# A change to a kernel

A Trainium2 kernel in Tile. Each change is traced through the code before it is run; then its result is given, and at the end why.

## The inputs

From the reference program:

~~~python
D_MODEL = 1024
BATCH = 1
SEQ = 2048
DEPTH = 1
GRID_W = 64
CTX_LEN = 256
MIX_WIDTH = D_MODEL
RG_WIDTH = MIX_WIDTH // 2
RG_BLOCKS = 8
RG_BLOCK = RG_WIDTH // RG_BLOCKS
RG_C = 8.0
CONV_W = 4
CONV_PAD_L = (CONV_W - 1) // 2
CONV_PAD_R = CONV_W - 1 - CONV_PAD_L
HG_WIDTH = MIX_WIDTH - RG_WIDTH
HG_HEAD = 128
HG_HEADS = HG_WIDTH // HG_HEAD
HG_CHUNK = 64
IN_SIZES = (RG_WIDTH, RG_WIDTH, HG_WIDTH, HG_WIDTH, HG_WIDTH, HG_WIDTH, HG_WIDTH)
N_IN = sum(IN_SIZES)
N_GROUPS = 4
EXPERTS_PER_GROUP = 8
N_EXPERTS = N_GROUPS * EXPERTS_PER_GROUP
TOP_K = 2
D_EXPERT = D_MODEL // 2
MOE_BLOCK = 256
ALPHA = (2.0 * DEPTH) ** 0.25
BETA = (8.0 * DEPTH) ** -0.25
LN_EPS = 1e-6
kernel_name = "hymba_rglru_hgrn2_hmoe_deepnorm_prefix"
~~~

The reference program's inputs, by name, type and shape:

~~~text
x: float32 [1, 2048, 1024]
c: float32 [1, 1024]
ctx: float32 [1, 256, 1024]
c_ctx: float32 [1024]
ada_w: float32 [1, 1024, 6144]
ada_b: float32 [1, 6144]
w_in: float32 [1, 1024, 3584]
rg_conv_w: float32 [1, 4, 512]
rg_conv_b: float32 [1, 512]
rg_gate_w: float32 [1, 2, 2, 8, 64, 64]
rg_gate_b: float32 [1, 2, 2, 512]
rg_lambda: float32 [1, 2, 512]
hg_lb_logits: float32 [2, 2, 512]
hg_norm_g: float32 [1, 512]
w_out: float32 [1, 1024, 1024]
ln1_g: float32 [1, 1024]
ln1_b: float32 [1, 1024]
router_g_w: float32 [1, 1024, 4]
router_g_b: float32 [1, 4]
router_e_w: float32 [1, 1024, 32]
router_e_b: float32 [1, 32]
exp_w1: float32 [1, 32, 1024, 512]
exp_w3: float32 [1, 32, 1024, 512]
exp_w2: float32 [1, 32, 512, 1024]
ln2_g: float32 [1, 1024]
ln2_b: float32 [1, 1024]
~~~

## The kernel

This version passes the check below. Parts that the changes do not touch are left out, as marked.

~~~python
from contextlib import ExitStack
import concourse.bass as bass
import concourse.tile as tile
from concourse import mybir
from concourse._compat import with_exitstack
from concourse.masks import make_identity
F32 = mybir.dt.float32
F32R = mybir.dt.float32r
I32 = mybir.dt.int32
U8 = mybir.dt.uint8
U32 = mybir.dt.uint32
AF = mybir.ActivationFunctionType
ALU = mybir.AluOpType
AX = mybir.AxisListType
PSUM = bass.MemoryType.PSUM
DRAM = bass.MemoryType.DRAM
D = 1024
L = 2048
LC = 256
W = 768
PASSES = ((256, 0), (0, 512), (0, 1280))
SPILL = 1280
KC = 8
NTILE = L // 128
ALPHA = 2.0 ** 0.25
EPS = 1e-6
FAR = -3.0e38
ASTAT = (1, 3, 5, 7, 9, 11, 13)
DADD = (3, 7, 11, 15)
LAG = 1
ROWS = [288] + [224] * 4 + [176] * 3 + [160] * 2 + [144] * 4 + [128] * 6 + [112] * 2 + [96] + [80] * 9
NOV = 30
PAST = 136
# ... lines 34 to 40 stand in the diff
    300fale 000lfae 500aelf 600leaf 100lfae 400alfe 200fale 101lefa 200alfe 220ealf 311ealf 311fale 310flae
    510aelf 610lefa 111lfae 500alfe 111fale 411lefa 210alfe 210ealf 311ealf 311fale 310flae 510aefl 610lefa
    111lfae 500alfe 211fale 412lefa 200alfe 210ealf 311ealf 311fale 310flae 510aelf 610lefa 102lfae 500lfae
    211fale 411lefa 210alfe 210ealf 311ealf 610eafl 211elaf 101lfea 301lfae 501elfa 420aefl 000efal 101lfea
    520lfea 510leaf 311elfa 501flae 300flae 601afel 610eafl 211elaf 101ealf 301lfae 501elfa 210aelf 300flea
    501lfea 520lfea 510leaf 311elaf 501flae 300flae 601elaf 610eafl 211elaf 601ealf 301lfae 501elaf 210aefl
    300feal 101lfea 520lfea 510afel 311elaf 601flae 300flae 601afel 610eafl 211elaf 101ealf 302lfae 501elfa
    200aefl 401efal 100lfea 520lfea 510leaf 311elaf 501flae 300flae 201afel 111fale 301ealf 100leaf 211alef
    501efla 200afle 401ealf 211afel 120afle 201efal 211aefl 010alfe 111fale 301ealf 111leaf 410alef 511fela
    200afle 411ealf 220lfae 220afle 601efal 211aefl 010alfe 111fale 300ealf 111leaf 211alef 511fela 200afle
    411ealf 211lfea 220afle 601efal 202aefl 010alfe 111fale 301ealf 110leaf 211fael 511fela 200alfe 411ealf
    120lfae 220afle 601efal 211aefl 010alfe 311fale 301flae 501afel 311flae 301eafl 304efal 300feal 310aelf
""".split()
RGX, RGG, HQ, HFF, HFB, HI, HG = (512 * i for i in range(7))
def cut(ap, off, dims):
    return bass.AP(tensor=ap.tensor, offset=ap.offset + off, ap=[list(ap.ap[0])] + [[s, n] for s, n in dims])
def rev(ap):
    (s, n) = ap.ap[-1]
    return bass.AP(tensor=ap.tensor, offset=ap.offset + s * (n - 1), ap=[list(ap.ap[0]), [-s, n]])
@with_exitstack
def hymba_kernel(ctx, tc, xT, ctxT, x, small, rows, ada_w, w_in, gate_w, w_out, router_w, w1, w3, w2, out):
    nc = tc.nc
    dve, act, pe, pool, sp = nc.vector, nc.scalar, nc.tensor, nc.gpsimd, nc.sync
    dram = ctx.enter_context(tc.tile_pool(name="dram", bufs=1, space=DRAM))
    modD = dram.tile([1, 4096], F32, name="modD")
    woD = dram.tile([D, D], F32, name="woD")
    oD = dram.tile([L, 512], F32, name="oD")
    hgD = dram.tile([512, L], F32, name="hgD")
    rgD = dram.tile([512, L], F32, name="rgD")
    qbD = dram.tile([4, 128, SPILL], F32, name="qbD")
    ubD = dram.tile([4, 128, SPILL], F32, name="ubD")
    sbD = dram.tile([4, 128, SPILL], F32, name="sbD")
    rsD = dram.tile([4, 2, 128, 4, W], F32, name="rsD")
    u2D = dram.tile([L + PAST, D], F32, name="u2D")
    accD = dram.tile([L + PAST, D], F32, name="accD")
    idxD = dram.tile([32 * LE, 2], I32, name="idxD")
    otD = dram.tile([1, 2 * (NOV + 2)], I32, name="otD")
    const = ctx.enter_context(tc.tile_pool(name="const", bufs=1))
    early = ctx.enter_context(ExitStack())
    big = ctx.enter_context(ExitStack())
    upool = early.enter_context(tc.tile_pool(name="upool", bufs=1))
    fk = early.enter_context(tc.tile_pool(name="fk", bufs=1))
    tmp = big.enter_context(tc.tile_pool(name="tmp", bufs=2))
    ca = big.enter_context(tc.tile_pool(name="ca", bufs=1))
    heads = ctx.enter_context(ExitStack())
    hgp = heads.enter_context(tc.tile_pool(name="hgp", bufs=1, side="right"))
    ident = const.tile([128, 128], F32, name="ident")
    make_identity(nc, ident)
    sm = ca.tile([128, 108], F32, name="sm")
    sp.dma_start(sm, small)
    cT = sm[:, 0:16].rearrange("p (k v) -> p k v", v=2)
    adab = sm[:, 16:32]
    convw = sm[:, 32:48].rearrange("p (t w) -> p t w", w=4)
    convb = sm[:, 48:52]
    gateb = sm[:, 52:68].rearrange("p (d g t) -> p d g t", d=2, g=2)
    lam = sm[:, 68:76].rearrange("p (d t) -> p d t", d=2)
    lbl = sm[:, 76:92].rearrange("p (l d h) -> p l d h", l=2, d=2)
    normg = sm[:, 92:96]
    psT = ctx.enter_context(tc.tile_pool(name="psT", bufs=2, space=PSUM))
    psP = early.enter_context(tc.tile_pool(name="psP", bufs=3, space=PSUM))
    psA = early.enter_context(tc.tile_pool(name="psA", bufs=2, space=PSUM))
    psO = early.enter_context(tc.tile_pool(name="psO", bufs=1, space=PSUM))
    start = ctx.enter_context(ExitStack())
    start.enter_context(tc.manual_schedule())
    lbc = ca.tile([128, 2, 4], F32, name="lbc")
    omlb = ca.tile([128, 2, 4], F32, name="omlb")
    rate = ca.tile([128, 2, 4], F32, name="rate")
    nrate = ca.tile([128, 2, 4], F32, name="nrate")
    sil = ca.tile([128, KC, 2], F32, name="sil")
# ... lines 110 to 197 left out
    def unit_fetch(c0):
        raw = upool.tile([128, KC, 128], F32, name="wr", tag="wr", bufs=NWR)
        sp.dma_start(raw, w_in[c0 // 128])
        return raw
    def unit_split(raw):
        hi = upool.tile([128, KC, 128], F32R, name="wh", tag="wh", bufs=2)
        lo = upool.tile([128, KC, 128], F32R, name="wl", tag="wl", bufs=2)
        split(hi, lo, raw)
        return hi, lo
    def split(hi, lo, raw, eng=dve):
        act.copy(hi, raw)
        eng.tensor_sub(lo, raw, hi.bitcast(F32))
    BLOCKS = [[(0, 256), (256, 512)], [(0, 384), (384, 384)], [(0, 384), (384, 384)]]
# ... lines 211 to 214 left out
    def fetch_u(p, bi, k, n, pl, tag, bufs):
        q0, x0 = PASSES[p]
        b0, bn = BLOCKS[p][bi]
        src = xT[:, x0 + b0 - q0:x0 + b0 - q0 + bn] if b0 >= q0 else ctxT[:, b0:b0 + bn]
        t = pl.tile([128, n, bn], F32, name="ur", tag=tag, bufs=bufs)
# ... lines 220 to 229 left out
    def mod_sum(n0, also=()):
        pr = psP.tile([128, 512], F32, name="pr", tag="pp")[:2, :]
        for k in range(0, KC, 2):
            aw = mod_fetch(n0, k)
            for kk in range(2):
                pe.matmul(pr, sil[:, k + kk, :], aw[:, kk, :], start=k + kk == 0, stop=k + kk == KC - 1)
# ... lines 236 to 276 left out
    def build_u(p, bi, raws):
        q0, x0 = PASSES[p]
        b0, bn = BLOCKS[p][bi]
        v = 0 if b0 >= q0 else 1
        def fetch(m):
            while len(raws) < min(m, KC):
# ... lines 283 to 285 left out
        uh = upool.tile([128, KC, bn], F32R, name="uh", tag=f"uh{bi}")
        ul = upool.tile([128, KC, bn], F32R, name="ul", tag=f"ul{bi}")
        u[p, bi] = uh, ul
        for k in range(KC):
            pool.tensor_scalar(raws[k], raws[k], sc1[k // 4][:, k % 4, v:v + 1], sh1[k // 4][:, k % 4, v:v + 1], op0=ALU.mult, op1=ALU.add)
            split(uh[:, k, :], ul[:, k, :], raws[k])
            fetch(k + 1 + NUR)
            yield
    def proj(w, u, n, between, mid=3):
        (wh, wl), (uh, ul) = w, u
        ps = psP.tile([128, 512], F32, name="pp", tag="pp")[:, :n]
        for k in range(KC):
            pe.matmul(ps, wh[:, k, :], uh[:, k, :], start=k == 0, stop=False)
            pe.matmul(ps, wh[:, k, :], ul[:, k, :], start=False, stop=False)
            pe.matmul(ps, wl[:, k, :], uh[:, k, :], start=False, stop=k == KC - 1)
# ... lines 301 to 303 left out
    def gated(nh):
# ... lines 305 to 307 left out
        for k in range(KC):
            raw = tmp.tile([128, 512], F32, name="wog", tag="mraw", bufs=1)
            sp.dma_start(raw, w_out[128 * k:128 * k + 128, s])
            yield
            pool.tensor_mul(raw, raw, g)
            pool.dma_start(woD[128 * k:128 * k + 128, s], raw)
            yield
    def mods():
        for g in range(8):
            acc = tmp.tile([128, 512], F32, name="macc", tag="macc", bufs=1)
            for k in range(KC):
                raw = tmp.tile([128, 512], F32, name="mraw", tag="mraw", bufs=1)
                sp.dma_start(raw, ada_w[128 * k:128 * k + 128, 2048 + 512 * g:2560 + 512 * g])
                yield
                if k == 0:
                    pool.tensor_scalar(acc, raw, sil[:, k, 0:1], None, op0=ALU.mult)
                else:
                    pool.tensor_scalar(raw, raw, sil[:, k, 0:1], None, op0=ALU.mult)
                    pool.tensor_add(acc, acc, raw)
                yield
            r = fk.tile([1, 512], F32, name="mr", tag="ev", bufs=3)
            sp.dma_start(r, rows[0:1, 512 * g:512 * g + 512])
            yield
            ps = psT.tile([128, 512], F32, name="pmr", tag="pt")
            pe.matmul(ps[0:1, :], ones[:, 0:1], acc, start=True, stop=True)
            dve.tensor_add(r, ps[0:1, :], r)
            sp.dma_start(modD[:, 512 * g:512 * g + 512], r)
            if g < 2:
                yield from gated(g)
    S = ca.tile([128, 4, 2, 128], F32, name="S")
    pool.memset(S, 0.0)
    fbs = ca.tile([128, 4, SPILL // 128], F32, name="fbs")
    class Head:
        def __init__(self, h, p):
            self.h, self.p = h, p
            self.F = fk.tile([128, 2, W], F32, name="F", tag="F", bufs=2)
            self.K = fk.tile([128, 2, W], F32, name="K", tag="K", bufs=2)
        def forget(self, d):
            F, K, h, dd = self.F, self.K, self.h, 1 - d
            def evac(ps, b0, bn):
                act.activation(F[:, d, b0:b0 + bn], ps, AF.Sigmoid)
                act.activation(K[:, d, b0:b0 + bn], ps, AF.Sigmoid, scale=-1.0)
                s = slice(b0, b0 + bn)
                dve.tensor_scalar(F[:, d, s], F[:, d, s], omlb[:, dd, h:h + 1], lbc[:, dd, h:h + 1], op0=ALU.mult, op1=ALU.add)
                dve.tensor_scalar(K[:, d, s], K[:, d, s], omlb[:, dd, h:h + 1], None, op0=ALU.mult)
            return evac
        def query(self, ps, b0, bn):
            if b0 == XBLOCKS[self.p][0][0]:
                self.q = hgp.tile([128, W], F32, name="q", tag="q")
            q = self.q[:, b0:b0 + bn]
            act.activation(q, ps, AF.Sigmoid)
            dve.tensor_mul(q, q, ps)
        def value(self, ps, b0, bn):
            if b0 == 0:
                self.vT = hgp.tile([128, W], F32, name="vT", tag="vT")
            act.copy(self.vT[:, b0:b0 + bn], ps)
        def turn_value(self):
            self.v = hgp.tile([128, NCH, 128], F32, name="v", tag="v", bufs=2)
            for c0 in (0, 3):
                pt = psT.tile([128, 4, 128], F32, name="pt", tag="pt")
                for c in range(3):
                    pe.transpose(pt[:, c, :], self.vT[:, 128 * (c0 + c):128 * (c0 + c) + 128], ident)
                act.copy(self.v[:, c0:c0 + 3, :], pt[:, :3, :])
        def gate(self, ps, b0, bn):
            q0, x0 = PASSES[self.p]
            g = fk.tile([128, 512], F32, name="hgt", tag="ev", bufs=3)[:, :bn]
# ... lines 374 to 380 stand in the diff
            c_x = q0 // 128
            nx = n - c_x
            groups = GROUPS[p]
            A = hgp.tile([128, n, 128], F32, name="A", tag="A")
            q = self.q
            k0 = hgp.tile([128, T], F32, name="k0", tag="km", bufs=3)
            dve.tensor_add(k0[:, q0:], K[:, 0, q0:], K[:, 1, q0:])
            Q = hgp.tile([128, 2, T], F32, name="Q", tag="Q")
            dve.tensor_tensor(Q[:, :, q0:], q[:, None, q0:].to_broadcast([128, 2, T - q0]), F[:, :, q0:], op=ALU.mult)
            yield
            for c0, m in groups:
                pa = psA.tile([128, 4, 128], F32, name="pa", tag="pa")
                for c in range(m):
                    s = slice(128 * (c0 + c), 128 * (c0 + c) + 128)
                    pe.matmul(pa[:, c, :], k0[:, s], q[:, s], start=True, stop=True)
                dve.tensor_tensor(A[:, c0:c0 + m, :], pa[:, :m, :], ident[:, None, :].to_broadcast([128, m, 128]), op=ALU.mult)
            for lv in range(7):
                b = 1 << lv
                nb = T // b
                xb = q0 // b
                km = hgp.tile([128, T], F32, name="km", tag="km", bufs=3)
                act.copy(cut(km, q0, [(2 * b, (nb - xb) // 2), (1, b)]), cut(K, T + q0, [(2 * b, (nb - xb) // 2), (1, b)]))
                act.copy(cut(km, q0 + b, [(2 * b, (nb - xb) // 2), (1, b)]), cut(K, q0 + b, [(2 * b, (nb - xb) // 2), (1, b)]))
                ka = cut(K, b, [(T - b, 2), (2 * b, nb // 2), (1, b)])
                dve.tensor_tensor(ka, ka, cut(F, 0, [(nb + 1, 2), (2, nb // 2), (0, b)]), op=ALU.mult)
                F2 = hgp.tile([128, 2, nb // 2], F32, name="F2", tag="F2" if lv % 2 == 0 else "F4")
                dve.tensor_tensor(F2, cut(F, 0, [(nb, 2), (2, nb // 2)]), cut(F, 1, [(nb, 2), (2, nb // 2)]), op=ALU.mult)
                yield
                for c0, m in groups:
                    pa = psA.tile([128, 4, 128], F32, name="pa", tag="pa")
                    for c in range(m):
                        s = 128 * (c0 + c)
                        pe.matmul(pa[:, c, :], km[:, s:s + 128], cut(Q, s, [(2 * b, 64 // b), (T + b, 2), (1, b)]), start=True, stop=True)
                    dve.copy_predicated(A[:, c0:c0 + m, :], masks[:, None, lv, :].to_broadcast([128, m, 128]), pa[:, :m, :])
                qa = cut(Q, q0, [(T + b, 2), (2 * b, (nb - xb) // 2), (1, b)])
                dve.tensor_tensor(qa, qa, cut(F, xb + 1, [(nb - 1, 2), (2, (nb - xb) // 2), (0, b)]), op=ALU.mult)
                F = F2
                if lv == 1:
                    self.turn_value()
            v = self.v
            if p < 2:
                sp.dma_start(qbD[h][:, x0:x0 + 128 * nx], Q[:, 0, q0:])
                dve.tensor_copy(fbs[:, h, x0 // 128:x0 // 128 + nx], F[:, 0, c_x:])
            Uf = hgp.tile([128, n, 128], F32, name="Uf", tag="km", bufs=3)
            Ub = hgp.tile([128, n, 128], F32, name="Ub", tag="km", bufs=3)
            for c0 in range(0, n, 2):
                pt = psT.tile([128, 2, 2, 128], F32, name="ptk", tag="pt")
                for d in range(2):
                    for c in range(2):
                        pe.transpose(pt[:, d, c, :], K[:, d, 128 * (c0 + c):128 * (c0 + c) + 128], ident)
                kT = fk.tile([128, 2, 2, 128], F32, name="kT", tag="ev", bufs=3)
                act.copy(kT, pt)
                yield
                pu = psT.tile([128, 2, 2, 128], F32, name="pu", tag="pt")
                for d in range(2):
                    for c in range(2):
                        pe.matmul(pu[:, d, c, :], kT[:, d, c, :], v[:, c0 + c, :], start=True, stop=True)
                act.copy(Ub[:, c0:c0 + 2, :], pu[:, 0])
                act.copy(Uf[:, c0:c0 + 2, :], pu[:, 1])
            S0 = [tmp.tile([128, 128], F32, name="S0", tag=f"S0{d}", bufs=1) for d in range(2)]
            keep = [hgp.tile([128, n, 128], F32, name="keep", tag=f"keep{d}") for d in range(2)]
            def chain(d, U, order):
                dve.tensor_copy(S0[d], S[:, h, d, :])
                st, cur = {}, S0[d]
                for c in order:
                    st[c] = cur
# ... lines 447 to 465 left out
            for c0, m in groups:
# ... lines 467 to 476 left out
                t0 = x0 + 128 * c0 - q0
                act.dma_start(oD[t0:t0 + 128 * m, 128 * h:128 * h + 128].rearrange("(c p) v -> p c v", p=128), o[:, :m, :])
# ... lines 479 to 494 left out
    class Lru:
        def __init__(self, t, p):
            self.t, self.p = t, p
        def conv(self, ps, b0, bn):
            t = self.t
            if b0 == 0:
# ... lines 501 to 504 left out
            xc = self.xc[:, b0:b0 + bn]
            row = 64 if b0 >= PASSES[self.p][0] else bn
# ... lines 507 to 515 left out
        def gates(self, b0, bn):
            t = self.t
            s = slice(b0, b0 + bn)
            for d in range(2):
                for g, dst in ((0, self.a(d)[:, s]), (1, self.u(d)[:, s])):
                    pg = psP.tile([128, 512], F32, name="pg", tag="pp")[:, :bn]
# ... lines 522 to 551 left out
        def gelu_in(self, ps, b0, bn):
            act.copy(self.st[:, 3, b0:b0 + bn], ps)
# ... lines 554 to 556 left out
        def back(self, a, u, hg=None, t0=None):
# ... lines 558 to 562 left out
            if hg is not None:
                dve.tensor_add(hb, hb, hg[0])
                dve.tensor_mul(hb, hb, hg[1])
                pool.dma_start(rgD[128 * t:128 * t + 128, t0:t0 + n], hb)
# ... lines 567 to 579 left out
            yield
            self.back(all4[:, 0, :n0], all4[:, 1, :n0], (all4[:, 2, :n0], all4[:, 3, :n0]), PASSES[0][1])
    slots = []
    def add(p, c0, blocks, evac, then=None):
        for i, (b0, bn) in enumerate(blocks):
            slots.append((p, c0, 0 if b0 == 0 else 1, b0, bn, evac, then if i == len(blocks) - 1 else None))
    scans, todo = [], []
    def plan(i, p):
        hd, lr = [], []
        c = 128 * i
        def head():
            if not hd:
                hd.append(Head(i, p))
            return hd[0]
        def lru():
            if not lr:
                lr.append(Lru(i, p))
            return lr[0]
        def start_scan():
            scans.append(head())
        def conv(ps, b0, bn):
            lru().conv(ps, b0, bn)
            todo.append(lambda: lru().gates(b0, bn))
        def middle():
            todo.append(lambda: lru().steps())
        def finish():
            todo.append(lambda: lru().gelu())
            todo.append(lambda: lru().close())
        def hgrn():
            add(p, HFF + c, BLOCKS[p], lambda ps, b0, bn: head().forget(1)(ps, b0, bn))
            add(p, HFB + c, BLOCKS[p], lambda ps, b0, bn: head().forget(0)(ps, b0, bn))
            add(p, HQ + c, XBLOCKS[p], lambda ps, b0, bn: head().query(ps, b0, bn))
            add(p, HI + c, BLOCKS[p], lambda ps, b0, bn: head().value(ps, b0, bn), start_scan)
        def rglru():
            add(p, RGX + c, BLOCKS[p], conv, middle)
            add(p, RGG + c, XBLOCKS[p], lambda ps, b0, bn: lru().gelu_in(ps, b0, bn), finish)
        def outgate():
            add(p, HG + c, XBLOCKS[p], lambda ps, b0, bn: head().gate(ps, b0, bn))
        return hgrn, rglru, outgate
    for p in range(3):
        parts = [plan(i, p) for i in range(4)]
        for hgrn, rglru, outgate in parts:
            hgrn()
            rglru()
            if p < 2:
                outgate()
        if p == 2:
            for part in parts:
                part[2]()
    for si in range(len(slots), 3, -1):
        a, b, c, d = slots[si - 4:si]
        turn = si == len(slots) or slots[si][0] != d[0] or (si - 4 > 0 and slots[si - 5][0] != a[0])
        if turn and [x[2] for x in (a, b, c, d)] == [0, 1, 0, 1]:
            slots[si - 4:si] = [a, c, b, d]
    units = []
    for sl in slots:
        if sl[:2] not in units:
            units.append(sl[:2])
    uses = [units.index(sl[:2]) for sl in slots]
    last_use = {n: si for si, n in enumerate(uses)}
    last_block = {}
    for si, sl in enumerate(slots):
        last_block[sl[0], sl[2]] = si
    wo = []
    def wo_places(parts):
        for n, tag in parts:
            hi, lo = (upool.tile([128, n, D], F32R, name="wo" + x, tag=tag % x, bufs=2 if n == 1 else 1) for x in "hl")
# ... lines 647 to 668 stand in the diff
        fill = []
        state = dict(scan=None)
        def split_to(m):
            while len(ws) < min(m, len(units)):
                ws.append(unit_split(raws[len(ws)]))
                fetch_to(len(ws) + NWR)
        def fetch_to(m):
            while len(raws) < min(m, len(units)):
                raws.append(unit_fetch(units[len(raws)][1]))
        def later():
            if todo:
                f = todo.pop(0)
                if callable(f):
                    f = f()
                if f is not None and next(f, 0) != 0:
                    todo.insert(0, f)
        def step():
            if state["scan"] is None and scans:
                state["scan"] = scans.pop(0).run()
            if state["scan"] is not None and next(state["scan"], 0) == 0:
                state["scan"] = None
        def filler(n=1):
            for _ in range(n):
                if fill and next(fill[0], 0) == 0:
                    fill.pop(0)
        done = []
        fetch_to(1 + NWR)
        for _ in build_u(0, 0, u00):
            pass
        for _ in build_u(0, 1, u01):
            pass
        mod, tables = mods(), init_tables()
        for si, (p, c0, bi, b0, bn, evac, then) in enumerate(slots):
            if si == 3:
                level_masks()
            n = uses[si]
            while fill and (p, bi) in [x for x, g in done if g in fill]:
                filler()
            split_to(n + 1)
            mid, now, after = (int(v) for v in TURNS[si][:3])
            def advance(m):
                for _ in range(m):
                    step()
            ps = proj(ws[n], u[p, bi], bn, lambda: advance(now), mid)
            fresh = []
            if p < 2:
                if last_block[p, 0] - 2 == si:
                    ahead = build_u(p + 1, 0, [])
                    next(ahead)
                if last_block[p, bi] == si:
# ... lines 719 to 725 stand in the diff
                if ch == 'e':
                    evac(ps, b0, bn)
                elif ch == 'f':
                    filler()
                elif ch == 'a':
                    advance(after)
                else:
                    later()
            filler(3)
            if then is not None:
                then()
            if p == 2 and last_block[p, bi] == si:
                wo_places([((3, "u%s0"), (1, "w%s")), ((4, "u%s1"),)][bi])
                if bi == 0:
                    fresh.append(wo_split())
            elif si < 5:
                next(tables, 0)
            elif not fill:
                next(mod, 0)
                if si % MODS[p] == 0:
                    next(mod, 0)
            filler()
            fill += fresh
            if si - len(slots) in EXTRA:
                later()
        for _ in mod:
            pass
        while state["scan"] is not None or scans or todo or fill:
            step()
            later()
            filler()
    project()
    start.close()
    heads.close()
    def rows_to(pl, name, lo, n=D, src=None):
        t = pl.tile([128, n], F32, name=name)
        act.dma_start(t, (rows if src is None else src)[0:1, lo:lo + n].to_broadcast([128, n]))
        return t
    def rstd_of(pl, var, n, scale, eng=dve):
        r = pl.tile([128, n], F32, name="rstd")
        eng.tensor_scalar(r, var, scale, EPS, op0=ALU.mult, op1=ALU.add)
        pool.tensor_tensor(r, r, nhalf[:, :n], op=ALU.pow)
        return r
    with ExitStack() as st:
        fl = st.enter_context(tc.tile_pool(name="fl", bufs=3, side="right"))
        big.close()
        fc = st.enter_context(tc.tile_pool(name="fc", bufs=1))
        fp = st.enter_context(tc.tile_pool(name="fp", bufs=2))
        fs = st.enter_context(tc.tile_pool(name="fs", bufs=2))
        st.enter_context(tc.manual_schedule())
        fk4 = [fk.tile([128, 2 * W], F32, name=n, tag=t, bufs=2) for n, t in (("sq", "F"), ("l1g", "K"), ("l1b", "F"), ("l2g", "K"))]
        l1g, l1b, l2g = (t[:, :D] for t in fk4[1:])
        l2b = fc.tile([128, D], F32, name="l2b")
        sc2 = fp.tile([128, D], F32, name="fu")
        rw = fk4[3][:, D:D + 40 * KC].rearrange("p (k e) -> p k e", e=40)
        rb = fc.tile([128, 40], F32, name="rb")
        def constants():
            pool.memset(rb[:, 4:8], FAR)
            pool.memset(rw[:, :, 4:8], 0.0)
            for t, src, lo in ((l1g, rows, 4096), (l1b, rows, 4096 + D), (l2g, modD, 2 * D), (l2b, modD, D), (rb[:, 0:4], rows, 4096 + 4 * D), (rb[:, 8:40], rows, 4100 + 4 * D)):
                n = t.shape[-1]
                sp.dma_start(t, src[0:1, lo:lo + n].to_broadcast([128, n]))
            rk = router_w.rearrange("(k p) e -> p k e", p=128)
            sp.dma_start(rw[:, :, 0:4], rk[:, :, 0:4])
            sp.dma_start(rw[:, :, 8:40], rk[:, :, 4:36])
        M, Y, U, E = {}, {}, {}, {}
        scattered = []
        spacer = fc.tile([1, 1], F32, name="spacer")
        def loads(i):
# ... lines 795 to 804 left out
            sp.dma_start(d["hg"], hgD[:, r0:r0 + 128].rearrange("(h p) t -> p h t", p=128))
            d["m"] = fl.tile([128, KC, 128], F32, name="fm", bufs=3)
            sp.dma_start(d["m"][:, 0:4, :], rgD[:, r0:r0 + 128].rearrange("(h p) t -> p h t", p=128))
            d["x"] = fp.tile([128, D], F32, name="fx", bufs=4)
# ... lines 809 to 820 left out
        def head_stat(i):
# ... lines 822 to 824 left out
            sq = fk4[0][:, D:D + 128]
# ... lines 826 to 832 left out
        def mixed(i):
# ... lines 834 to 838 left out
            mh = fp.tile([128, KC, 128], F32R, name="mh")
            ml = fp.tile([128, KC, 128], F32R, name="ml")
            act.copy(mh, d["m"])
            d["s"] = mh, ml
        def mixed_low(i):
# ... lines 844 to 846 left out
            d["r"] = fp.tile([128, D], F32, name="fr")
            d["bs"] = fs.tile([128, 2, 6], F32, name="bs")
        def outproj(i, nh, between):
# ... lines 850 to 852 left out
            ps = psP.tile([128, 512], F32, name="py", tag="pp")
            for k in range(KC):
                pe.matmul(ps, mh[:, k, :], wo[k][0][:, s], start=k == 0, stop=False)
                pe.matmul(ps, ml[:, k, :], wo[k][0][:, s], start=False, stop=False)
                pe.matmul(ps, mh[:, k, :], wo[k][1][:, s], start=False, stop=k == KC - 1)
# ... lines 858 to 873 left out
        def affine(i):
            r = M.pop(i)["r"]
            u2 = U[i] = fp.tile([128, D], F32, name="fu")
# ... lines 877 to 886 left out
        def turn_u(i):
            u2 = U.pop(i)
            uT = fp.tile([128, KC, 128], F32, name="uT", bufs=1)
# ... lines 890 to 895 left out
        def logits(i, k):
            if k == 0:
                E[i] = psA.tile([128, 40], F32, name="pl", tag="pa")
            pe.matmul(E[i], U[i][:, k, :], rw[:, k, :], start=k == 0, stop=k == KC - 1)
# ... lines 900 to 941 left out
            yield
            dve.reciprocal(wt[:, 0:1], c[:, 5:6])
            yield
            dve.tensor_scalar(wt[:, 1:2], wt[:, 0:1], c[:, 4:5], None, op0=ALU.mult)
        def count(i):
            ee, ho, both = E.pop(i)
            pc = psA.tile([128, 2, 32], F32, name="pc", tag="pa")
            pe.matmul(pc[:, 0, :], tri, both, start=True, stop=True)
            pe.matmul(pc[:, 1, :], ones, both, start=True, stop=True)
            E[i] = ee, ho, pc
        def place(i):
            ee, ho, pc = E.pop(i)
            pos = fs.tile([128, 32], F32, name="pos")
            dve.tensor_add(pos, pc[:, 0, :], base)
            dve.tensor_add(base, base, pc[:, 1, :])
            dve.tensor_tensor(ho, ho, pos[:, None, :].to_broadcast([128, 2, 32]), op=ALU.mult)
            sl = fs.tile([128, 2], F32, name="sl")
            dve.tensor_reduce(sl, ho, axis=AX.X, op=ALU.add)
            dve.scalar_tensor_tensor(dest[:, i, :], ee, float(LE), sl, op0=ALU.mult, op1=ALU.add)
            for k in range(2):
                pool.memset(spacer, 0.0)
                sc = pool.indirect_dma_start(out=idxD, out_offset=bass.IndirectOffsetOnAxis(ap=dest[:, i, k:k + 1], axis=0),
                                        in_=tok[:, i, k, :], in_offset=None)
                for other in scattered:
                    tc.declare_no_dep(sc.ins, other.ins, reason="every slot is one token's")
                scattered.append(sc)
        lead = fs.tile([128, 32], F32, name="lead", bufs=1)
        def choose():
            most = fs.tile([128, 8], F32, name="gm")
            which = fs.tile([128, 8], U32, name="gi")
            c = fs.tile([128, 8], F32, name="c")
            dve.max(most, base)
            dve.max_index(which, most, base)
            dve.tensor_copy(lead_e, which[0:1, 0:1])
            dve.tensor_copy(c[:, 0:1], which[:, 0:1])
            dve.tensor_scalar(lead, iota, c[:, 0:1], None, op0=ALU.is_equal)
            dve.scalar_tensor_tensor(base, lead, 128.0, base, op0=ALU.mult, op1=ALU.max)
            e = nc.values_load(lead_e[0:1, 0:1], engines=(mybir.EngineType.SP,), min_val=0, max_val=31)
            sp.dma_start(lead_ix, idxD[bass.ds(e * LE, 128), :])
            X = upool.tile([128, D], F32, name="X0", tag="wr", bufs=2)
            pool.indirect_dma_start(out=X, out_offset=None, in_=u2D, in_offset=bass.IndirectOffsetOnAxis(ap=lead_ix[:, 0:1], axis=0))
            return e, X
        def turn_lead(X):
            pts = []
            for k0 in (0, 4):
                pt = psT.tile([128, 4, 128], F32, name="ptx", tag="pt")
                for k in range(4):
                    pe.transpose(pt[:, k, :], X[:, 128 * (k0 + k):128 * (k0 + k) + 128], ident)
                pts.append(pt)
            return pts
        def ranks():
            key, cmp, oh = (fs.tile([32, 32], F32, name=n, bufs=1) for n in ("key", "cmp", "oh"))
            kcol = fs.tile([32, 1], F32, name="kcol", bufs=1)
            dve.scalar_tensor_tensor(key, base[:32], 32.0, iota[:32], op0=ALU.mult, op1=ALU.subtract)
            dve.scalar_tensor_tensor(key, lead[:32], float(1 << 20), key, op0=ALU.mult, op1=ALU.add)
            dve.tensor_mul(cmp, key, ident[:32, :32])
            dve.tensor_reduce(kcol, cmp, axis=AX.X, op=ALU.add)
            dve.tensor_scalar(cmp, key, kcol, None, op0=ALU.is_gt)
            dve.tensor_reduce(rank, cmp, axis=AX.X, op=ALU.add)
            dve.tensor_scalar(oh, iota[:32], rank, None, op0=ALU.is_equal)
            pt = psA.tile([128, 64], F32, name="ptt", tag="pa")
            pe.matmul(pt[0:1, :32], ecol, oh, start=True, stop=True)
            dve.tensor_copy(etab[0:1], pt[0:1, :32])
        order = [12, 11, 10, 15, 14, 13] + list(range(9, -1, -1))
        LEAD = NTILE - 3
        at = lambda j, f: f(order[j]) if 0 <= j < NTILE else None
# ... lines 1008 to 1013 stand in the diff
            def between0(k):
                if k == 2:
                    at(j - 2, turn_u)
            def between1(k):
                if k == 1:
                    at(j - 3, count)
                at(j - 2, lambda i: logits(i, k))
            at(j - 1, lambda i: post(i, 1))
            at(j - 1, stats1)
            for _ in range(3):
                next(top, 0)
            if on:
                outproj(order[j], 0, between0)
            else:
                between0(2)
            if j == 0:
                dve.tensor_scalar(sc2, l2g, 1.0, None, op0=ALU.add)
                dve.tensor_mul(l2g, sc2, l1g)
                dve.tensor_mul(sc2, sc2, l1b)
                dve.tensor_add(l2b, l2b, sc2)
                pool.tensor_scalar(l1g, l1g, ALPHA, None, op0=ALU.mult)
                pool.tensor_scalar(l1b, l1b, ALPHA, None, op0=ALU.mult)
            at(j - 1, norm1)
            for x_ in top:
                if x_:
                    break
            at(j - 1, affine)
            for _ in top:
                pass
            if on:
                post(order[j], 0)
            at(j + 2, head_norm)
# ... lines 1046 to 1051 stand in the diff
            else:
                for k in range(KC):
                    between1(k)
            at(j - 3, place)
            if j - 3 == LEAD:
                lead_reg, lead_x = choose()
            at(j + 2, head_scale)
            at(j - 1, stores)
        lead_pt = turn_lead(lead_x)
        ranks()
    early.close()
    tb = ctx.enter_context(tc.tile_pool(name="tb", bufs=1))
    otab = tb.tile([1, 2, NOV + 2], I32, name="otab")
    tabs = tb.tile([32, 6, 32], F32, name="tabs")
    tcol = tb.tile([32, 8], F32, name="tcol")
    start2 = ctx.enter_context(ExitStack())
    start2.enter_context(tc.manual_schedule())
    oh, col, cge, le, eq, j128 = (tabs[:, n, :] for n in range(6))
    ccol, erank, cnt, ov, oend, n1, n2 = (tcol[:, n:n + 1] for n in range(7))
    def overflow():
        dve.tensor_scalar(j128, iota[:32], 128.0, None, op0=ALU.mult)
        dve.tensor_scalar(oh, iota[:32], rank, None, op0=ALU.is_equal)
        dve.tensor_mul(col, base[:32], ident[:32, :32])
        dve.tensor_reduce(ccol, col, axis=AX.X, op=ALU.add)
        yield
        pt = psT.tile([128, 512], F32, name="ptt", tag="pt")
        pe.matmul(pt[:32, 0:1], oh, ecol, start=True, stop=True)
        pe.matmul(pt[:32, 1:2], oh, ccol, start=True, stop=True)
        dve.tensor_copy(erank, pt[:32, 0:1])
        dve.tensor_scalar(cnt, pt[:32, 1:2], nfix, None, op0=ALU.subtract)
        dve.tensor_scalar(cge[:, :16], j128[:, :16], cnt, None, op0=ALU.is_lt)
        dve.tensor_reduce(ov, cge[:, :16], axis=AX.X, op=ALU.add)
        yield
        pt = psT.tile([128, 512], F32, name="ptt", tag="pt")
        pe.matmul(pt[:32, 0:1], tri[:32, :32], ov, start=True, stop=False)
        pe.matmul(pt[:32, 0:1], ident[:32, :32], ov, start=False, stop=True)
        dve.tensor_copy(oend, pt[:32, 0:1])
        dve.tensor_scalar(le, iota[:32], oend, None, op0=ALU.is_ge)
        yield
        pt = psT.tile([128, 512], F32, name="ptt", tag="pt")
        pe.matmul(pt[:32, :32], ones[:32, :32], le, start=True, stop=True)
        dve.tensor_scalar(eq, pt[:32, :32], ecol, None, op0=ALU.is_equal)
        dve.scalar_tensor_tensor(n1, erank, float(LE), nfix, op0=ALU.mult, op1=ALU.add)
        dve.tensor_scalar(n2, ov, -128.0, None, op0=ALU.mult)
        yield
        pt = psT.tile([128, 512], F32, name="ptt", tag="pt")
        pe.matmul(pt[0:1, 0:32], erank, eq, start=True, stop=True)
        pe.matmul(pt[0:1, 32:64], n1, eq, start=True, stop=False)
        pe.matmul(pt[0:1, 32:64], n2, le, start=False, stop=True)
        pe.matmul(pt[0:1, 64:65], ones[:32, 0:1], ov, start=True, stop=True)
        pool.memset(otab, 0)
        dve.tensor_copy(otab[0:1, 0, :NOV], pt[0:1, :NOV])
        dve.tensor_add(otab[0:1, 1, :NOV], pt[0:1, 32:32 + NOV], j128[0:1, :NOV])
        dve.tensor_copy(otab[0:1, 0, NOV:NOV + 1], pt[0:1, 64:65])
        sp.dma_start(otD, otab[0:1].rearrange("p a n -> p (a n)"))
    gc = ctx.enter_context(tc.tile_pool(name="gc", bufs=1))
    l2b = gc.tile([128, D], F32, name="l2b")
    with ExitStack() as st:
        psH = st.enter_context(tc.tile_pool(name="psH", bufs=2, space=PSUM))
        psY = st.enter_context(tc.tile_pool(name="psY", bufs=2, space=PSUM))
        er = st.enter_context(tc.tile_pool(name="er", bufs=NRAW))
        eu = st.enter_context(tc.tile_pool(name="eu", bufs=NUP))
        ed = st.enter_context(tc.tile_pool(name="ed", bufs=NDOWN))
        ex = st.enter_context(tc.tile_pool(name="ex", bufs=2))
        eg = st.enter_context(tc.tile_pool(name="eg", bufs=1))
        g2 = rows_to(eg, "g2", 3 * D, src=modD)
# ... lines 1118 to 1125 left out
        def split(raw, n):
            pl = eu if n < 8 else ed
            hi = pl.tile([128, 1024], F32R, name="whi", tag="whi")
            lo = pl.tile([128, 1024], F32R, name="wlo", tag="wlo")
            act.copy(hi, raw)
            dve.tensor_sub(lo, raw, hi.bitcast(F32))
            k = 4 if n < 8 else 2
            return [t.rearrange("p (k c) -> p k c", k=k) for t in (hi, lo)]
# ... lines 1134 to 1137 left out
        def gather(ix, n):
            X = ex.tile([128, D], F32, name="X", tag="X", bufs=3)
# ... lines 1140 to 1156 left out
        def put(py, ix, n):
            y = ex.tile([128, D], F32, name="y", tag="y")
# ... lines 1159 to 1164 left out
        class Block:
# ... lines 1166 to 1168 left out
            def slots(self):
# ... lines 1170 to 1172 left out
            def places(self):
                x = ex.tile([128, KC, 2, 128], F32R, name="xx", tag=self.slot, bufs=1)
# ... lines 1175 to 1186 left out
            def up(self, s):
# ... lines 1188 to 1190 left out
                for kk in range(4):
                    k = 4 * (s % 2) + kk
                    for g in range(2):
# ... lines 1194 to 1197 left out
                        pe.matmul(p, self.xh[:, k, :], wl[:, kk, :], start=False, stop=k == KC - 1, skip_group_check=True)
# ... lines 1199 to 1215 left out
        class Wide:
# ... lines 1217 to 1220 left out
            def slots(self):
# ... lines 1222 to 1224 left out
            def turn(self, i):
                n, m = self.n, self.m
                if i == 0:
                    self.x = ex.tile([128, KC, 2, n], F32R, name="xw", tag=self.slot, bufs=1)
# ... lines 1229 to 1231 left out
            def up(self, s, kk):
# ... lines 1233 to 1236 left out
                for fb in range(2):
                    f = slice(128 * fb, 128 * fb + 128)
                    for g in range(2):
# ... lines 1240 to 1242 left out
                        pe.matmul(p[:, :n], wl[:, kk, f], self.x[:, k, 0, :], start=False, stop=k == KC - 1)
# ... lines 1244 to 1267 left out
        while many or one:
            if many:
                sched.append(many.pop(0))
            if one:
                sched.append(one.pop())
# ... lines 1273 to 1275 left out
        for s_, r in enumerate(sched):
            o = 0 if s_ else 128
            if o:
                blocks.append((s_, 0, o, False))
            blocks.append((s_, o, ROWS[r] - o, True))
# ... lines 1281 to 1292 left out
        state = dict(fetch=0, split=0, up=0, down=0)
# ... lines 1294 to 1298 left out
        def pump(m):
            while m and state["split"] < len(pieces):
                s_, n = pieces[state["split"]]
                if (n < 8 and 8 * s_ + n - NUP >= state["up"]) or (n >= 8 and 4 * s_ + n - 8 - NDOWN >= state["down"]):
                    return
                weights[s_][n] = split(raws.pop((s_, n)), n)
                state["split"] += 1
                fetch_to(state["split"] + NRAW)
                m -= 1
        if True:
# ... lines 1309 to 1314 left out
            def place(t):
                if len(B) <= t < nb:
                    s_, o, n, _ = blocks[t]
                    slot = "xw" if wide[t] or (not wide[t - 1] and B[t - 1].slot == "xs") else "xs"
                    B.append((Wide if wide[t] else Block)(reg(s_) * LE + o, n, weights[s_], slot))
                    B[t].slots()
# ... lines 1321 to 1335 left out
            def late(t):
                if t == nb // 2:
                    sp.dma_start(l2b, rows[0:1, 4096 + 3 * D:4096 + 4 * D].to_broadcast([128, D]))
            fetch_to(2)
            B.append(Block(reg(0) * LE, 128, weights[0], "xs"))
# ... lines 1341 to 1347 left out
            for t in range(nb):
                for s_ in range(4):
# ... lines 1350 to 1367 left out
                    elif s_ >= 2:
                        turn(t + 1, s_ - 2)
                    pump(2)
                    if s_ == 0:
                        if t:
                            prepare(t + 2)
                        late(t)
# ... lines 1375 to 1387 left out
        with tc.For_i(0, nov) as i:
# ... lines 1389 to 1394 left out
            b.slots()
# ... lines 1396 to 1398 left out
            for n in range(12):
                b.w[n] = split(fetch(e, n), n)
# ... lines 1401 to 1407 left out
    with ExitStack() as st:
# ... lines 1409 to 1412 left out
        l2row = gs.tile([1, D], F32, name="l2row", bufs=1)
        sp.dma_start(l2row, rows[0:1, 4096 + 2 * D:4096 + 3 * D])
        f = [gp.tile([128, D], F32, name="f") for _ in range(NTILE)]
        for i in range(NTILE):
            sp.dma_start(f[i], accD[128 * i:128 * i + 128, :])
        l2g = psG.tile([128, D], F32, name="l2g")
# ... lines 1419 to 1421 left out
        def stats2(i):
            mv[i] = gs.tile([128, 2], F32, name="mv2")
            if i in ASTAT:
                sq = gp.tile([128, D], F32, name="sq2", bufs=1)
                act.activation(sq, f[i], AF.Identity, scale=-1.0 / D, accum_out=mv[i][:, 0:1])
# ... lines 1427 to 1432 left out
        def scale2(i):
            rs[i] = rstd_of(gs, mv[i][:, 1:2], 1, 1.0 / D if i in ASTAT else 1.0)
# ... lines 1435 to 1450 left out
def lay(i):
# ... lines 1452 to 1456 left out
    cc = np.stack([i["c"][0], i["c_ctx"]], -1).reshape(KC, 128, 2).transpose(1, 0, 2).reshape(128, 16)
# ... lines 1458 to 1465 left out
    w_in = i["w_in"][0].reshape(KC, 128, 28, 128).transpose(2, 1, 0, 3)
# ... lines 1467 to 1472 left out
def kernel(**inputs):
# ... lines 1474 to 1479 left out
    for name in _INS:
        a = np.ascontiguousarray(laid[name])
        arrays[f"in_{name}_dram"] = a
        args.append(nc.dram_tensor(f"in_{name}_dram", a.shape, mybir.dt.from_np(a.dtype), kind="ExternalInput").ap())
    args.append(nc.dram_tensor("out_0_dram", (L, D), F32, kind="ExternalOutput").ap())
# ... lines 1485 to 1487 left out
    return r.results[0]["out_0_dram"].reshape(1, L, D)
~~~

## The check

Each version is built for the chip and then run in the instruction-level simulator with its race detector on. The run must end, and the outputs must be finite and agree with the reference within bounds. A version can fail by a data race, a semaphore race, a deadlock, NaN or inf, wrong values, a read of memory that it has not written, or a refusal by the build. The simulator fills memory that was never written with NaN and refuses most reads of bytes that still belong to an earlier tile. Tile gives a tile its slot at its first write; tiles of one tag take their slots in the order in which the code first writes them, while other ready work may be reordered; a deadlock over slots is found when the kernel is built.

## Change 1, to the kernel above

~~~diff
--- before.py
+++ after.py
@@ -34,7 +34,7 @@
 LE = L + 128
 NRAW, NUP, NDOWN = 8, 9, 4
 NWR, NUR = 2, 4
-SPOOL = ()
+WO_LATE = 2
 EXTRA = (-9, -8, -2, -1)
 MODS = (4, 8, 4)
 TURNS = """
@@ -374,7 +374,7 @@
             act.activation(g, ps, AF.Sigmoid)
             dve.scalar_tensor_tensor(g, g, normg[:, self.h:self.h + 1], ps, op0=ALU.mult, op1=ALU.mult)
             t0 = x0 + b0 - q0
-            sp.dma_start(hgD[128 * self.h:128 * self.h + 128, t0:t0 + bn], g)
+            (pool if self.p == 2 and self.h == 3 and b0 else sp).dma_start(hgD[128 * self.h:128 * self.h + 128, t0:t0 + bn], g)
         def run(self):
             h, p, F, K, T, n = self.h, self.p, self.F, self.K, W, NCH
             q0, x0 = PASSES[p]
@@ -647,22 +647,24 @@
             for k in range(n):
                 wo.append((hi[:, k, :], lo[:, k, :]))
     wraw = []
-    def wo_fetch(m):
+    def wo_fetch(m, late=None):
         while len(wraw) < min(m, KC):
             j = len(wraw)
-            if j in (4, 5):
+            if late is not None:
+                wraw.append(late.tile([128, D], F32, name="fr"))
+            elif j in (4, 5):
                 wraw.append(upool.tile([128, D], F32, name="wr", tag="wr", bufs=2))
             else:
                 wraw.append(fk.tile([128, D], F32, name="wor", tag="FK"[j % 2], bufs=2))
             sp.dma_start(wraw[j], woD[128 * j:128 * j + 128, :])
     def wo_split():
-        for j in range(KC):
+        for j in range(KC - WO_LATE):
             while j >= len(wo):
                 yield
             wo_fetch(j + 1)
-            split(*wo[j], wraw[j], pool if j in SPOOL else dve)
+            split(*wo[j], wraw[j])
             if j >= 1:
-                wo_fetch(j + 5)
+                wo_fetch(min(j + 5, KC - WO_LATE))
             yield
     def project():
         raws, ws = [raw0], [w0]
@@ -719,7 +721,7 @@
                     fresh.append(build_u(p + 1, 1, []) if bi else ahead)
                     done.append(((p + 1, bi), fresh[0]))
             elif si >= len(slots) - 6:
-                wo_fetch(2 if si < len(slots) - 2 else 4 if len(ws) < len(units) else 8)
+                wo_fetch(2 if si < len(slots) - 2 else 4 if len(ws) < len(units) else KC - WO_LATE)
             if n + 1 >= len(ws) and (n == 0 or last_use[n - 1] <= si):
                 split_to(n + 2)
             for ch in TURNS[si][3:]:
@@ -1008,6 +1010,8 @@
         for j in range(-3, NTILE + 4):
             on = 0 <= j < NTILE
             at(j + 3, loads)
+            if j == -3:
+                wo_fetch(KC, fp)
             if j == -2:
                 constants()
             top = iter(()) if not 0 <= j - 3 < NTILE else top2(order[j - 3])
@@ -1046,6 +1050,9 @@
             at(j + 1, mixed)
             at(j + 2, head_sum)
             at(j + 1, mixed_low)
+            if j == -1:
+                for k in range(KC - WO_LATE, KC):
+                    split(*wo[k], wraw[k])
             at(j + 2, head_stat)
             if on:
                 outproj(order[j], 1, between1)
~~~

### Trace

1. Hunks in order.
 - `SPOOL = ()` becomes `WO_LATE = 2`.
 - The `hgD` store in `Head.gate` moves to the pool queue for pass 2, head 3, second block.
 - `wo_fetch` gains `late`, which draws `name="fr"` tiles from a given pool.
 - `wo_split` runs over 6 indices, loses the engine argument and caps its prefetch at 6.
 - `project` asks for `KC - WO_LATE` in place of 8.
 - At j = -3, `wo_fetch(KC, fp)` loads woD rows 768 to 1023.
 - At j = -1, `split` runs on wo[6] and wo[7].

2. Names. `SPOOL` was read only in the replaced `split(*wo[j], wraw[j], pool if j in SPOOL else dve)` among the printed lines; left-out lines are not judged. `pool` in `gate` is the enclosing function's `nc.gpsimd`; it resolves. `late` is a parameter, so the later `def late(t)` does not touch it.

3. Which `split` does j = -1 call? The enclosing function binds that name twice: `def split(hi, lo, raw, eng=dve)` near the start and `def split(raw, n)` in the expert phase. Both are the same local of `hymba_kernel`. The second `def` executes only after `early.close()`, so at j = -1 the three-argument form is still bound. `split(*wo[k], wraw[k])` passes hi, lo and raw. The loop variable k is also harmless: `between0`, `between1` and `logits` take their own k.

4. The pool store. `PASSES[2]` is (0, 1280). The printed `BLOCKS[2]` gives a second block (384, 384); with that block t0 = 1664 and the store ends at 2048, inside hgD. XBLOCKS itself is left out. The source g is an SBUF fk tile, and source and destination are both float32, so the Pool queue has no cast and no PSUM operand.
 - Is it ordered with the reader? `loads` reads hgD with `sp.dma_start(d["hg"], hgD[:, r0:r0 + 128]...)`. The Trainium skill (DMA page) says that two DMAs are ordered only by a wait on the completion semaphore. hgD is a tile of the `dram` pool, so the read-after-write is recorded on it and a wait is emitted whichever queue wrote. `manual_schedule` fixes the order of instructions; the tracked accesses remain.
 - Can it block Pool? It waits for the activation and `scalar_tensor_tensor` that produce g, both earlier in the code. No cycle forms.

5. `wo_fetch` and `wo_split` by hand. Early calls ask for 2, then 4, then 6.
 - Tiles: j = 0 F, 1 K, 2 F, 3 K, 4 and 5 `wr` with two slots.
 - `wo_split` at j = 0 does fetch(1) and a split. At j = 1 it does fetch(2), a split and fetch(min(6, 6)). At j = 5 it does fetch(6) and a split, then ends.
 - Index 6 is never reached inside `project`, so no F or K tile is asked for a third time. The old j = 6 and 7 fetches, which needed the splits of j = 0 or 1 first, are gone; that removes waits from sp.
 - Is the generator exhausted? The end loop `while state["scan"] is not None or scans or todo or fill` drains fill. `while j >= len(wo): yield` ends, since `wo_places` has added 4 + 4 entries by the last block of each bi. So len(wraw) is 6 on leaving.

6. The fk reuse after that. `fk4` takes F, K, F, K with two slots each. Its tiles wait for wor 0 to 3, all split in `project`. With two fewer predecessors no slot is lost. `l1b` and `l1g` are first written in `constants` at j = -2, behind those splits in the code.

7. j = -3. `wo_fetch(KC, fp)` makes wraw[6] and wraw[7], each [128, 1024] float32. Does this grow fp? `d["r"] = fp.tile([128, D], F32, name="fr")` has the same name, shape and pool, so the tag `fr` with bufs=2 already holds 2 × 4096 bytes per partition. No space is added. The DMA reads woD[768:896] and woD[896:1024], whole rows. Their writers are both halves of `pool.dma_start(woD[128 * k:128 * k + 128, s], raw)` in `gated`, emitted by `mods`, which `for _ in mod: pass` exhausts inside `project`. So the bytes are written and tracked.
 - The fp bytes may lie over tmp or ca, closed by `big.close()`. Every user of those is earlier in the code, so waiting on them points backward only.

8. Slots of `fr`: could the pair starve or be overwritten by d["r"]? Order of first writes: wraw[6] and wraw[7] at j = -3. At j = -1 `mixed_low(order[0])` calls `fp.tile(... name="fr")` ahead of the new split, which looks like a third tile of a two-slot tag before its release.
 - A slot is given at the first write, not at the call. The printed part of `mixed_low` after that call only makes `d["bs"]`. Nothing can write `d["r"]` before the call.
 - The consumer sequence is `outproj`, then `post(order[0], 0)` at j = 0, behind the j = -1 splits. The body of `post` is left out, but it is the first printed call that can fill r.
 - So the first r waits for the split of wraw[6], which waits on a DMA from j = -3. All edges go backward in code order; this closes without a cycle.
 - Middle trip, j = 5: r of order[5] takes a slot released by an earlier `stores`, with the two late tiles long gone.

9. The wo destination. wo[6] and wo[7] are `hi[:, 2, :]`, `hi[:, 3, :]` and the lo counterparts of the (4, `u%s1`) pair: 4 × 1024 elements, equal to the 8 × 512 of the first pass's u tile. The slot was taken by the split of wo[4]; the late write goes into another part of the same live tile. upool stays open until `early.close()`.

10. Is wo[6] written before it is read? `outproj(order[0], 0, between0)` at j = 0 is the first matmul over k = 6, 7, since `on` is false for j < 0. The splits stand at j = -1, after `mixed_low`. The tracked access makes pe wait for act's hi and dve's lo. `act.copy` rounds into F32R and `dve.tensor_sub` has two SBUF inputs, both starting at partition 0, so the Vector engine page's warning on differing quadrants is not met.

11. Neighbours on the engines. On act the two copies stand between `mixed_low` and `head_stat`; on dve the two subtractions likewise. Each waits only on sp loads issued two trips earlier, and those sp loads wait on nothing that act or dve does later. sp's queue at j = -3 is `loads(order[0])`, then the two fetches, then the next trip; none needs a j = -1 result.

12. Weighing. No fault was found. The riskiest access is the loan of the `fr` slots across `mixed_low`'s `fp.tile` call; it is closed by the first write of r coming only after that call, in `post(order[j], 0)` at j = 0, behind `split(*wo[k], wraw[k])`. The remaining doubt is the left-out bodies of `post` and `loads`. The forecast is that the version will pass.

Verdict before the run: it passes the check (chance of passing: 88 in 100).

### Result

The version passed the check.

## Why change 1 passed

A near version deadlocked:

~~~text
DeadlockException: Deadlock detected!
Tile l1g_9228 (needed by I-9260, InstDMACopy from kernel.py::787) is waiting for a slot of tag 'K' of pool 'fk' (bufs=2); all of that tag's slots are held by l2g_9230, wor_9248.
If the tiles on a line above must be live at the same time, raise bufs= for their tag or give some of them another tag.
  line 1490, in kernel: with tile.TileContext(nc) as tc:
~~~

From that version to this one:

~~~diff
--- before.py
+++ after.py
@@ -35,5 +35,5 @@
 NRAW, NUP, NDOWN = 8, 9, 4
 NWR, NUR = 2, 4
-WO_LATE = 3
+WO_LATE = 2
 EXTRA = (-9, -8, -2, -1)
 MODS = (4, 8, 4)
@@ -648,8 +648,10 @@
                 wo.append((hi[:, k, :], lo[:, k, :]))
     wraw = []
-    def wo_fetch(m):
+    def wo_fetch(m, late=None):
         while len(wraw) < min(m, KC):
             j = len(wraw)
-            if j in (4, 5):
+            if late is not None:
+                wraw.append(late.tile([128, D], F32, name="fr"))
+            elif j in (4, 5):
                 wraw.append(upool.tile([128, D], F32, name="wr", tag="wr", bufs=2))
             else:
@@ -1010,5 +1012,5 @@
             at(j + 3, loads)
             if j == -3:
-                wo_fetch(KC)
+                wo_fetch(KC, fp)
             if j == -2:
                 constants()
~~~

The easiest place to break is where the last two `woD` row tiles live between their load at j = -3 and their split at j = -1. `constants()` runs between, at j = -2, and first writes the `fk4` tiles `l1g`, `l1b` and `l2g`.

The near version called `wo_fetch(KC)`, so j = 7 took tag `"FK"[j % 2]`, that is K, with `bufs=2`. The message names the pair holding K: `l2g_9230` and `wor_9248`. `l2g` gets its slot through `pool.memset(rw[:, :, 4:8], 0.0)`, since `rw` is a slice of `fk4[3]`. The DMA into `l1g`, I-9260, then needs a slot that only the split of the `wor` tile frees, and that split stands later, at j = -1. The message shows the holders and not the whole chain; likely the fixed order of `manual_schedule` keeps the split behind the waiting DMA.

Here `wo_fetch(KC, fp)` draws both tiles from tag `fr`. `WO_LATE = 2` matches that tag's two slots, and no printed write of `d["r"]` precedes the splits. F and K hold only wor 0 to 3, split inside `project()`. Three late tiles in `fr` were not run.

The deciding rule, from the check's text and the message: slots are taken at first write, and in the near version the release placed behind the waiter did not serve it.

On a chip. No chip run of this version is shown, and a pass in the simulator leaves that open.

The trace in hindsight. The forecast was right. Step 8 decided it, by separating the `fp.tile` call in `mixed_low` from the first write of r; step 6 adds that F and K are free by then. Two details are false, and neither changes the forecast. Step 11 says that each late operation waits only on sp loads, but `dve.tensor_sub(lo, raw, hi.bitcast(F32))` also waits for act's hi. Step 5 lists a request for 4, which is not made if `XBLOCKS[2]` matches `BLOCKS[2]`: the last unit is then already split three slots before the end, so the request goes from 2 to 6. Step 8 rests on the left-out body of `post`, and step 4 takes `XBLOCKS[2]` to match `BLOCKS[2]`. The pass settles, for this check, the `fr` slot order, the late splits and the `hgD` store from the pool queue. Step 6 did not say that a late tile in K would block `l1g`, which is what the near version's run shows.

To carry over. When a load is moved ahead of other first writes while its consumer moves behind them, list for its tag every tile first written between the two, and check that the tag has a slot for each without the late release.
